# A change to a kernel

A Trainium2 kernel in Tile for eight cores. Each change is traced through the code before it is run; then its result is given, and at the end why.

## The inputs

From the reference program:

~~~python
D_MODEL = 2048
BATCH = 1
SEQ = 256
DEPTH = 1
DIL_PAIRS = ((128, 1), (512, 4), (2048, 16))
N_GROUPS = len(DIL_PAIRS)
A_HEADS = 8
A_HEAD_DIM = 128
A_WIDTH = A_HEADS * A_HEAD_DIM
A_SPAN = 128
A_BLOCK = 128
G_HEADS = 4
G_DK = D_MODEL // 2
G_DV = D_MODEL
G_HK = G_DK // G_HEADS
G_HV = G_DV // G_HEADS
G_RANK = 16
G_TAU = 16.0
G_CHUNK = 64
N_BUCKETS = 32
MAX_DIST = 2048
D_FF = 5632
CONV_W = 3
LN_EPS = 1e-5
ALPHA = (2 * DEPTH) ** 0.25
BETA = (8 * DEPTH) ** -0.25
IN_SIZES = (A_WIDTH,) * (3 * N_GROUPS) + (G_DK, G_DK, G_DV, G_DV, G_RANK, D_MODEL, D_MODEL)
IN_COLS = sum(IN_SIZES)
kernel_name = 'hybrid_dilated_gla_convffn'
_drawn_inputs = setup_float32
def setup_float32(seed: int = 0) -> dict:
    key = jax.random.key(0)
    ks = jax.random.split(key, 20)
    def nrm(k, shape, scale):
        return jax.random.normal(k, shape, jnp.float32) * scale
    L = DEPTH
    return {
        'x': nrm(ks[0], (BATCH, SEQ, D_MODEL), 1.0),
        'w_in': nrm(ks[1], (L, D_MODEL, IN_COLS), D_MODEL ** -0.5),
        'gla_gate_w': nrm(ks[2], (L, G_RANK, G_DK), G_RANK ** -0.5),
        'gla_gate_b': nrm(ks[3], (L, G_DK), 0.1),
        'gla_norm_g': 1.0 + nrm(ks[4], (L, G_HV), 0.02),
        'w_proj_a': nrm(ks[5], (L, A_WIDTH, D_MODEL), A_WIDTH ** -0.5),
        'w_proj_b': nrm(ks[6], (L, G_DV, D_MODEL), G_DV ** -0.5),
        'w_out': nrm(ks[7], (L, D_MODEL, D_MODEL), BETA * D_MODEL ** -0.5),
        'rel_bias': nrm(ks[8], (N_BUCKETS, N_GROUPS * A_HEADS), 0.5),
        'ln1_g': 1.0 + nrm(ks[9], (L, D_MODEL), 0.02),
        'ln1_b': nrm(ks[10], (L, D_MODEL), 0.02),
        'ffn_w_gate': nrm(ks[11], (L, D_MODEL, D_FF), D_MODEL ** -0.5),
        'ffn_w_up': nrm(ks[12], (L, D_MODEL, D_FF), D_MODEL ** -0.5),
        'ffn_conv_w': nrm(ks[13], (L, CONV_W, D_FF), CONV_W ** -0.5),
        'ffn_conv_b': nrm(ks[14], (L, D_FF), 0.02),
        'ffn_w_down': nrm(ks[15], (L, D_FF, D_MODEL), BETA * D_FF ** -0.5),
        'ln2_g': 1.0 + nrm(ks[16], (L, D_MODEL), 0.02),
        'ln2_b': nrm(ks[17], (L, D_MODEL), 0.02),
    }
def setup_float32(seed=0):
    import zlib
    import numpy as np
    out = dict(_drawn_inputs(seed))
    spreads = {}
    factors = {'gla_gate_w': 3.372,
     'gla_gate_b': 8.0,
     'gla_norm_g': 23.999,
     'ln1_g': 2.671,
     'ln1_b': 2.724,
     'ffn_conv_b': 8.0,
     'ln2_g': 8.409,
     'ln2_b': 8.202,
     'rel_bias': 3.457}
    for name, (base, spread) in spreads.items():
        noise = np.random.default_rng([zlib.crc32(name.encode()), seed]).standard_normal(out[name].shape)
        drawn = base * np.exp(spread * noise) if base else spread * noise
        out[name] = __import__('jax').numpy.asarray(drawn.astype(out[name].dtype))
    for name, factor in factors.items():
        out[name] = (out[name] * factor).astype(out[name].dtype)
    return out
def setup_inputs():
    return {k: jnp.asarray(v).astype(jnp.bfloat16) for k, v in setup_float32(0).items()}
~~~

## The kernel

This version passes the check below.

~~~python
import math
import numpy as np
import ml_dtypes
import concourse.bass as bass
from concourse import mybir
BF = mybir.dt.bfloat16
F32 = mybir.dt.float32
AF = mybir.ActivationFunctionType
OP = mybir.AluOpType
AX = mybir.AxisListType
G = [list(range(8))]
ALL = ("core_a", "core_b", "hbm")
ALPHA = 2.0 ** 0.25
EPS = 1e-5
WINDOW = 3.2
EARLY = 5.0
TAILN = 70
NWARM = 6
NFILL = 0
VE_PIN = ()
SC_PIN = ()
bf16 = ml_dtypes.bfloat16
def input_shard_spec():
    return {
        "gla_gate_w": (None, None, ("core_a", "core_b")),
        "gla_gate_b": (None, ("core_a", "core_b")),
        "gla_norm_g": (None, "hbm"),
        "w_proj_a": (None, None, ALL),
        "w_proj_b": (None, None, ALL),
        "w_out": (None, None, ALL),
        "ffn_w_gate": (None, None, ALL),
        "ffn_w_up": (None, None, ALL),
        "ffn_conv_w": (None, None, ALL),
        "ffn_conv_b": (None, ALL),
        "ffn_w_down": (None, ALL, None),
    }
def _bucket(d):
    d = np.asarray(d)
    df = np.maximum(d, 1).astype(np.float32)
    large = 16 + (np.log(df / np.float32(16)) / np.float32(math.log(2048 / 16)) * np.float32(16)).astype(np.int32)
    return np.where(d < 16, d, np.minimum(large, 31))
def _consts():
    eye = np.eye(128, dtype=np.float32)
    hi = np.float32(bf16(ALPHA))
    lo = np.float32(ALPHA) - hi
    glam = np.ones((128, 192), np.float32)
    p = np.arange(128)[:, None] % 64
    glam[:, :64] = p <= np.arange(64)[None, :]
    blk = (np.arange(128)[:, None] // 8 == np.arange(128)[None, :] // 8).astype(np.float32) / 2048
    scan = np.ones((128, 512), np.float32)
    scan[:, ::64] = 0
    t = np.arange(384)
    d = 255 - t
    oh = np.zeros((32, 384), np.float32)
    ok = d >= 0
    oh[_bucket(np.maximum(d, 0))[ok], t[ok]] = 1
    neg = np.zeros((3, 384), np.float32)
    neg[0, ~((d >= 0) & (d <= 128))] = -1e30
    neg[1, ~((d >= 0) & (d % 4 == 0))] = -1e30
    neg[2, ~((d >= 0) & (d % 16 == 0))] = -1e30
    selq = (np.arange(128)[None, :] % 8 == np.arange(8)[:, None]).astype(np.float32)
    pair = np.zeros((8, 8, 128), np.float32)
    for c in range(8):
        pair[c, c // 2 * 2 : c // 2 * 2 + 2] = 1
    def rows(a, n=128):
        r = np.zeros((n, a.shape[1]), np.float32)
        r[: a.shape[0]] = a
        return r
    cb = np.concatenate([eye, eye[::-1], eye * hi, eye * lo, glam, np.ones((128, 128), np.float32), rows(selq)], 1).astype(bf16)
    cf = np.concatenate([blk, scan], 1).astype(np.float32)
    dyn = np.ones((8, 128, 129), np.float32)
    for c in range(8):
        if c % 3 == 0:
            dyn[c, :, 0] = 128.0 ** -0.5
        dyn[c, :, 1:] = rows(pair[c])
    return cb, cf, dyn, oh.astype(bf16), neg
class InOrder:
    def __init__(self, tc, eng, names):
        self._tc, self._eng, self._names = tc, eng, names
    def __getattr__(self, name):
        f = getattr(self._eng, name)
        if name not in self._names:
            return f
        def g(*a, **k):
            return self._tc.keep_in_program_order(f(*a, **k))
        return g
def engines(tc):
    nc = tc.nc
    pe = InOrder(tc, nc.tensor, ("matmul", "transpose"))
    ve = InOrder(tc, nc.vector, VE_PIN)
    sc = InOrder(tc, nc.scalar, SC_PIN)
    return pe, ve, sc, nc.gpsimd, nc.sync
def kernel(tc, ins, outs):
    nc = tc.nc
    pe, ve, sc, gp, sy = engines(tc)
    out = outs[0]
    x = ins["x"][0]
    w_in = ins["w_in"][0]
    cb_np, cf_np, dyn_np, oh_np, neg_np = _consts()
    oh_d = nc.inline_tensor(oh_np, name="c_oh")
    neg_d = nc.inline_tensor(neg_np, name="c_neg")
    cb_d = nc.inline_tensor(cb_np, name="c_bf")
    cf_d = nc.inline_tensor(cf_np, name="c_f32")
    dyn_d = nc.inline_tensor(dyn_np, name="c_dyn")
    wscr = nc.dram_tensor("wscr", [3, 384], BF)
    pid_s = sy.partition_id()
    pid_v = ve.partition_id()
    pid_a = sc.partition_id()
    with (
        tc.sbuf_pool(name="cst", bufs=1) as cp,
        tc.sbuf_pool(name="wts", bufs=1) as wp,
        tc.sbuf_pool(name="reg", bufs=1) as rg,
        tc.sbuf_pool(name="act", bufs=1) as ap_,
        tc.sbuf_pool(name="tmp", bufs=2) as tp,
        tc.psum_pool(name="ps", bufs=8) as pp,
    ):
        def psb(shape, dt=F32, name="ps"):
            return pp.tile(shape, dt, name=name, tag="ps")
        def T(shape, dt, name, tag=None):
            return ap_.tile(shape, dt, name=name, tag=tag or name)
        paced = []
        def wload(dst, src, after=None):
            sz = 1
            for v_ in dst.shape:
                sz *= v_
            run = dst.shape[-1] * 2
            cost = sz * 2 / 330e3 * max(1.0, 512 / run)
            d = sy.dma_start(out=dst, in_=src)
            dep = mybir.DependencyInfo(mybir.DependencyClass.Sync, mybir.DependencyReason.DATA)
            acc = cost
            for c_, nm in reversed(paced):
                if acc >= (WINDOW if 20 <= len(paced) < TAILN else EARLY):
                    tc.add_manual_dep(d.ins, nm, dep, reason="pace")
                    break
                acc += c_
            if after is not None:
                tc.add_manual_dep(d.ins, after.ins.name, dep, reason="hold")
            paced.append((cost, d.ins.name))
        sc.preload_act_table_set("natural_log_exp_and_others")
        x_sb = T([128, 2, 2048], BF, "x_sb", "t8")
        xv = x.rearrange("(t p) f -> p t f", p=128)
        cb = cp.tile([128, 960], BF, name="cb")
        sc.dma_start(out=cb[:, 0:128], in_=cb_d[:, 0:128])
        for q in range(4):
            (sc if q else sy).dma_start(out=x_sb[:, :, q * 512 : (q + 1) * 512], in_=xv[:, :, q * 512 : (q + 1) * 512])
        ident, Jr, aHi, aLo = (cb[:, i * 128 : (i + 1) * 128] for i in range(4))
        glam = cb[:, 512:704]
        ones = cb[:, 704:832]
        selq = cb[0:8, 832:960]
        wr = w_in.rearrange("(j p) c -> p j c", p=128)
        wlow = wr[:, :, 15360:15376]
        wA = rg.tile([128, 16, 256], BF, name="wA", offset=0)
        wVg = rg.tile([128, 16, 272], BF, name="wVg", offset=8192)
        wT1 = rg.tile([128, 16, 640], BF, name="wT1", offset=16896)
        wT2 = rg.tile([128, 16, 512], BF, name="wT2", offset=37376)
        wgr = [wp.tile([128, 8, 256], BF, name=f"wgr{k}") for k in range(2)]
        wma = [wp.tile([128, 8, 256], BF, name=f"wma{k}") for k in range(2)]
        wmb = [wp.tile([128, 8, 256], BF, name=f"wmb{k}") for k in range(2)]
        qoff = (pid_s % 2) * 1024 + (pid_s // 2) * 256 + 9216
        for c in range(4):
            s = slice(4 * c, 4 * c + 4)
            wload(wA[:, s, :], wr[:, s, bass.ds(qoff, 256)])
        for c in range(4):
            s = slice(4 * c, 4 * c + 4)
            wload(wVg[:, s, 0:256], wr[:, s, bass.ds(pid_s * 256 + 11264, 256)])
        wload(wVg[:, :, 256:272], wlow)
        junk = T([128, 512], BF, "junk", "hTa")
        ve.memset(junk[:], 0.0)
        warm = psb([128, 512])
        for _ in range(NWARM):
            pe.matmul(warm[:], lhsT=junk[:, 0:128], rhs=junk[:], start=True, stop=True)
        xT = T([128, 16, 256], BF, "xT")
        qk_ps = psb([128, 2, 256])
        def qk_mm(jc):
            for j in range(4 * jc, 4 * jc + 4):
                for t in range(2):
                    i_ = pe.matmul(qk_ps[:, t, :], lhsT=wA[:, j, t * 128 : (t + 1) * 128], rhs=xT[:, j, :], start=j == 0 and t == 0, stop=j == 15, skip_group_check=True)
            return i_
        for jc in range(4):
            pt = psb([128, 4, 256], BF)
            for j in range(4):
                for t in range(2):
                    pe.transpose(pt[:, j, t * 128 : (t + 1) * 128], x_sb[:, t, (4 * jc + j) * 128 : (4 * jc + j + 1) * 128], ident)
            ve.tensor_copy(xT[:, 4 * jc : 4 * jc + 2, :], pt[:, 0:2])
            xcopy = sc.copy(xT[:, 4 * jc + 2 : 4 * jc + 4, :], pt[:, 2:4])
            if jc:
                qk_mm(jc - 1)
        lastqk = qk_mm(3)
        order = mybir.DependencyInfo(mybir.DependencyClass.NoSync, mybir.DependencyReason.DATA)
        for _ in range(NFILL):
            f_ = pe.matmul(warm[:], lhsT=junk[:, 0:128], rhs=junk[:], start=True, stop=True)
            tc.add_manual_dep(f_.ins, lastqk.ins.name, order, reason="order")
        prow = cp.tile([64, 128], BF, name="prow")
        ve.memset(prow[:], 0.0)
        cf = cp.tile([128, 640], F32, name="cf")
        blk = cf[:, 0:128]
        scanm = cf[:, 128:640]
        oh = T([32, 384], BF, "oh", "p0")
        neg = T([3, 384], F32, "neg", "p1")
        dyn = cp.tile([128, 129], F32, name="dyn")
        scl = dyn[:, 0:1]
        pair = dyn[0:8, 1:129]
        gw = cp.tile([16, 256], BF, name="gw")
        tab = cp.tile([32, 3], BF, name="tab")
        lnsx = cp.tile([128, 1], F32, name="lnsx")
        ve.memset(lnsx[:], math.log(1.0 / 16))
        pairb = cp.tile([8, 128], BF, name="pairb")
        mhalf = cp.tile([128, 1], F32, name="mhalf")
        ve.memset(mhalf[:], -0.5)
        l1g, l1b, cw, cbias = ins["ln1_g"][0], ins["ln1_b"][0], ins["ffn_conv_w"][0], ins["ffn_conv_b"]
        def v128(a):
            return a.rearrange("(j p) -> j p", p=128)
        d_ = sc.dma_start(out=cf[:], in_=cf_d[:, :])
        tc.add_manual_dep(d_.ins, xcopy.ins.name, order, reason="order")
        sc.dma_start(out=gw[:], in_=ins["gla_gate_w"][0])
        sc.dma_start(out=prow[56:58, :], in_=v128(ins["gla_gate_b"][0]))
        sc.dma_start(out=prow[58:60, :], in_=v128(ins["gla_norm_g"][0]))
        sc.dma_start(out=prow[60:62, :], in_=l1g.rearrange("(r j p) -> r j p", p=128, j=2)[bass.ds(pid_a, 1)].rearrange("r j p -> (r j) p"))
        gp.dma_start(out=prow[0:16, :], in_=v128(l1g))
        gp.dma_start(out=prow[16:32, :], in_=v128(l1b))
        gp.dma_start(out=prow[32:47, :], in_=cw[:, 0:640].rearrange("i (b p) -> i b p", p=128))
        gp.dma_start(out=prow[47:50, 0:64], in_=cw[:, 640:704])
        gp.dma_start(out=prow[50:55, :], in_=v128(cbias[0, 0:640]))
        gp.dma_start(out=prow[55:56, 0:64], in_=cbias[0:1, 640:704])
        sc.dma_start(out=dyn[:], in_=dyn_d[bass.ds(pid_a, 1)].rearrange("a b c -> (a b) c"))
        d_ = sc.dma_start(out=cb[:, 128:960], in_=cb_d[:, 128:960])
        tc.add_manual_dep(d_.ins, xcopy.ins.name, order, reason="order")
        gp.dma_start(out=oh[:], in_=oh_d[:, :])
        gp.dma_start(out=neg[:], in_=neg_d[:, :])
        sc.dma_start(out=tab[:], in_=ins["rel_bias"].rearrange("b (g h) -> b g h", g=3)[:, :, bass.ds(pid_a, 1)].rearrange("b g h -> b (g h)"), allow_slow_non_contiguous=True)
        for c in range(8):
            s = slice(2 * c, 2 * c + 2)
            wload(wT1[:, s, :], wr[:, s, bass.ds(pid_s * 1024, 640)])
        for c in range(4):
            s = slice(4 * c, 4 * c + 4)
            wload(wT2[:, s, 0:384], wr[:, s, bass.ds(pid_s * 1024 + 640, 384)])
        for c in range(2):
            s = slice(8 * c, 8 * c + 8)
            wload(wT2[:, s, 384:512], wr[:, s, bass.ds(pid_s * 128 + 8192, 128)])
        lnq = T([8, 4, 256], BF, "lnq", "st")
        for i, nm in enumerate(("ln1_g", "ln1_b", "ln2_g", "ln2_b")):
            sy.dma_start(out=lnq[:, i, :], in_=ins[nm][0].rearrange("(q f) -> q f", q=8))
        xo = T([128, 2, 256], BF, "xo")
        sy.dma_start(out=xo[:], in_=xv[:, :, bass.ds(pid_s * 256, 256)])
        for w_, o_ in ((wgr, 13312), (wma, 15376), (wmb, 17424)):
            for k in range(2):
                wload(w_[k][:], wr[:, 8 * k : 8 * k + 8, bass.ds(pid_s * 256 + o_, 256)])
        wpb = wp.tile([128, 16, 256], BF, name="wpb")
        wpa = wp.tile([128, 8, 256], BF, name="wpa")
        wo = wp.tile([128, 16, 256], BF, name="wo")
        def load_proj(t_, nm, nj, after=None):
            v_ = ins[nm][0].rearrange("(j p) c -> p j c", p=128)
            for k in range(0, nj, 8):
                wload(t_[:, k : k + 8, :], v_[:, k : k + 8, :], after)
        load_proj(wpb, "w_proj_b", 16)
        load_proj(wpa, "w_proj_a", 8)
        gv = ins["ffn_w_gate"][0].rearrange("(j p) c -> p j c", p=128)
        uv = ins["ffn_w_up"][0].rearrange("(j p) c -> p j c", p=128)
        wgu = [rg.tile([128, 16, 512], BF, name="wgu0", offset=0)]
        wd = []
        def gu_piece(h_, u_, k, after=None):
            w_, c0 = ((256, 0), (256, 256), (192, 512))[h_]
            wload(wgu[h_][:, k : k + 4, u_ * w_ : (u_ + 1) * w_], (gv, uv)[u_][:, k : k + 4, c0 : c0 + w_], after)
        def load_wd(after=None):
            wdv = ins["ffn_w_down"][0]
            for kb, nm in enumerate(("wgr0", "wgr1", "wma0", "wma1", "wmb0", "wmb1")):
                rows = 128 if kb < 5 else 64
                t_ = wp.tile([128, 2048], BF, name=f"wd{kb}", tag=nm)
                for p0 in range(0, 128, rows):
                    wload(t_[p0 : p0 + rows, :], wdv[kb * 128 : kb * 128 + rows, :], after)
                wd.append(t_)
        wgu.append(rg.tile([128, 16, 512], BF, name="wgu1", offset=16384))
        wgu.append(rg.tile([128, 16, 384], BF, name="wgu2", offset=32768))
        qk_all = T([128, 8, 512], BF, "qk_all")
        ss_all = T([8, 512], BF, "ss_all")
        yb_all = T([128, 8, 512], BF, "yb_all")
        ya_all = T([128, 8, 256], BF, "ya_all")
        y_all = [T([128, 8, 256], BF, f"y_all{m}") for m in range(2)]
        hg_all = [T([128, 8, 258], BF, f"hg_all{m}") for m in range(2)]
        st_all = T([8, 1024], BF, "st_all")
        hres = T([128, 512], BF, "hres")
        recv0 = yb_all[:, :, 0:256]
        recv1 = [yb_all[:, :, 256 + 128 * m : 384 + 128 * m] for m in range(2)]
        fin_all = [qk_all[:, :, 256 * m : 256 * m + 256] for m in range(2)]
        shared = [qk_all, ss_all, yb_all, ya_all, *y_all, *hg_all, st_all, hres]
        with tc.collective(replica_groups=G, shared_outs=[t[:] for t in shared], sems=17) as cc:
            sems = list(cc.sems)
            def send(dst, src, whole, **kw):
                s = sems.pop(0)
                inc = cc.remote_dma_broadcast_einops(dst, src, remote_sem=s, **kw)
                cc.wait_inc(s, inc, acquire=[whole])
            body(nc, tc, locals())
def body(nc, tc, L):
    pe, ve, sc, gp, sy = engines(tc)
    class N:
        pass
    n = N()
    n.__dict__.update(L)
    psb, T, tp, cp, send = n.psb, n.T, n.tp, n.cp, n.send
    ident, Jr, aHi, aLo, glam, ones, blk, scanm = n.ident, n.Jr, n.aHi, n.aLo, n.glam, n.ones, n.blk, n.scanm
    AGP = "R p f -> S p R f"
    def mm(o, l, r, start, stop):
        return pe.matmul(o, lhsT=l, rhs=r, start=start, stop=stop, skip_group_check=True)
    xT = n.xT
    qk_ps = n.qk_ps
    qk_my = T([128, 2, 256], BF, "qk_my")
    qk_f = T([128, 2], F32, "qk_f")
    ve.tensor_copy(qk_my[:], qk_ps[:])
    ve.tensor_copy(qk_f[:, 0:1], qk_ps[:, 1, 255:256])
    vg_ps = [psb([128, 272]) for _ in range(2)]
    for j in range(16):
        for t in range(2):
            mm(vg_ps[t][:, 0:256], xT[:, j, t * 128 : (t + 1) * 128], n.wVg[:, j, 0:256], j == 0, j == 15)
    for j in range(16):
        for t in range(2):
            mm(vg_ps[t][:, 256:272], xT[:, j, t * 128 : (t + 1) * 128], n.wVg[:, j, 256:272], False, j == 15)
    vg = [T([128, 272], BF, f"vg{t}") for t in range(2)]
    ve.tensor_copy(vg[0][:], vg_ps[0][:])
    sc.copy(vg[1][:], vg_ps[1][:])
    my = T([128, 8, 256], BF, "my", "t8")
    att_ps = {}
    def att_mm(w, i0, cnt, j0, j1):
        if j0 == 0:
            for i in range(0, cnt, 2):
                att_ps[i0 + i] = psb([128, min(2, cnt - i), 256])
        for j in range(j0, j1):
            for i in range(cnt):
                r = mm(att_ps[i0 + i // 2 * 2][:, i % 2, :], w[:, j, i * 128 : (i + 1) * 128], xT[:, j, :], j == 0 and i % 2 == 0, j == 15)
        return r
    def att_out(i0, cnt):
        for i in range(0, cnt, 2):
            k = min(2, cnt - i)
            src, dst = att_ps[i0 + i], my[:, i0 + i : i0 + i + k, :]
            if (i0 + i) % 4 < 2:
                ve.tensor_scalar(dst, src[:], n.scl, None, OP.mult)
            else:
                sc.activation(dst, src[:], AF.Copy, scale=n.scl)
    am = att_mm(n.wT1, 0, 5, 0, 5)
    late = ve.tensor_copy(qk_my[:, 1, 255:256], qk_f[:, 0:1])
    tc.add_manual_dep(late.ins, am.ins.name, mybir.DependencyInfo(mybir.DependencyClass.Sync, mybir.DependencyReason.DATA), reason="hold")
    send(n.qk_all[:], qk_my[:].rearrange("p a b -> p (a b)"), n.qk_all[:], repeat=AGP)
    att_mm(n.wT1, 0, 5, 5, 6)
    ve.tensor_copy(n.pairb[:], n.pair)
    pps = psb([128, 64], BF)
    pe.transpose(pps[:], n.prow[:], ident[0:64, 0:64])
    pc = cp.tile([128, 64], F32, name="pc")
    ve.tensor_copy(pc[:], pps[:])
    for m in range(2):
        for k in range(2):
            ve.tensor_copy(n.hg_all[m][:, :, 256 + k], pc[:, 16 * k : 16 * k + 16].rearrange("p (r o) -> p r o", o=2)[:, :, m])
    wps = psb([3, 384])
    mm(wps[:], n.tab[:], n.oh[:], True, True)
    wrow = T([3, 384], BF, "wrow")
    ve.tensor_tensor(wrow[:], wps[:], n.neg[:], OP.add)
    gp.dma_start(out=n.wscr[:, :], in_=wrow[:])
    Brev = T([128, 3, 256], BF, "Brev")
    wa = n.wscr[:, :]
    gp.dma_start(out=Brev[:], in_=bass.AP(wa.tensor, 0, [[1, 128], [384, 3], [1, 256]]))
    glp = psb([16, 256], BF)
    for t in range(2):
        pe.transpose(glp[:, t * 128 : (t + 1) * 128], vg[t][:, 256:272], ident)
    glT = T([16, 256], BF, "glT")
    ve.tensor_copy(glT[:], glp[:])
    att_mm(n.wT1, 0, 5, 6, 9)
    zp = psb([128, 2, 256])
    for d in range(2):
        mm(zp[:, d, :], n.gw[:, d * 128 : (d + 1) * 128], glT[:], d == 0, True)
    att_mm(n.wT1, 0, 5, 9, 16)
    az = T([128, 2, 256], F32, "az", "A2k")
    mz = T([128, 2, 256], F32, "mz", "B2k")
    for d in range(2):
        sc.activation(az[:, d, :], zp[:, d, :], AF.Abs, bias=pc[:, 56 + d : 57 + d])
        ve.tensor_scalar(mz[:, d, :], zp[:, d, :], pc[:, 56 + d : 57 + d], 0.0, OP.add, OP.min)
    sc.activation(az[:], az[:], AF.Exp, scale=-1.0)
    sc.activation(az[:], az[:], AF.Ln, bias=1.0)
    ve.tensor_tensor(mz[:], mz[:], az[:], OP.subtract)
    cum = T([128, 8, 64], F32, "cum", "C2k")
    ve.tensor_tensor_scan(cum[:].rearrange("p a b -> p (a b)"), scanm, mz[:].rearrange("p a b -> p (a b)"), 0.0, OP.mult, OP.add)
    dl = T([128, 8, 64], F32, "dl", "D2k")
    ve.tensor_tensor(dl[:], cum[:, :, 63:64].to_broadcast([128, 8, 64]), cum[:], OP.subtract)
    E1 = T([128, 2, 256], F32, "E1", "A2k")
    E2 = T([128, 2, 256], F32, "E2", "B2k")
    E3 = dl[:].rearrange("p (d c) b -> p d (c b)", d=2)
    EL = T([128, 8], F32, "EL")
    c16 = 1.0 / 16
    cum2 = cum[:].rearrange("p (d c) b -> p d (c b)", d=2)
    sc.activation(E1[:], cum2, AF.Exp, scale=c16, bias=n.lnsx[:])
    sc.activation(E2[:], cum2, AF.Exp, scale=-c16)
    sc.activation(E3, E3, AF.Exp, scale=c16)
    sc.activation(EL[:], cum[:, :, 63], AF.Exp, scale=c16)
    base = (n.pid_v // 2) * 2
    qsl = n.qk_all[:, bass.ds(base, 1), :]
    ksl = n.qk_all[:, bass.ds(base + 1, 1), :]
    def f3(t_):
        return t_.rearrange("p (o d) c -> p o (d c)", o=1)
    qd = T([128, 2, 256], BF, "qd")
    ki = T([128, 2, 256], BF, "ki")
    ke = T([128, 2, 256], BF, "ke")
    ve.tensor_tensor(f3(qd[:]), qsl, f3(E1[:]), OP.mult)
    ve.tensor_tensor(f3(ki[:]), ksl, f3(E2[:]), OP.mult)
    ve.tensor_tensor(f3(ke[:]), ksl, f3(E3), OP.mult)
    qx = T([128, 2, 3, 64], BF, "qx")
    for d in range(2):
        e1, e2 = EL[:, 4 * d + 1 : 4 * d + 2], EL[:, 4 * d + 2 : 4 * d + 3]
        ve.tensor_scalar(qx[:, d, 0, :], qd[:, d, 128:192], e1, None, OP.mult)
        ve.tensor_scalar(qx[:, d, 1, :], qd[:, d, 192:256], e2, e1, OP.mult, OP.mult)
        ve.tensor_scalar(qx[:, d, 2, :], qd[:, d, 192:256], e2, None, OP.mult)
    att_out(0, 5)
    att_mm(n.wT2, 5, 3, 0, 16)
    att_out(5, 3)
    rcv = n.y_all[0]
    send(rcv[:], my[:], rcv[:], rearrange="R p S f -> S p R f")
    aS0 = T([128, 256], BF, "aS0")
    aS1 = T([128, 128], BF, "aS1")
    gp.memset(aS0[:], 0.0)
    gp.memset(aS1[:], 0.0)
    a0, a1 = psb([128, 256]), psb([128, 128])
    def ch(t_, d, c):
        return t_[:, d, c * 64 : (c + 1) * 64]
    for d in range(2):
        s, e = d == 0, d == 1
        mm(a0[0:64, 0:64], ch(ki, d, 0), ch(qd, d, 0), s, e)
        mm(a0[0:64, 64:128], ch(ke, d, 0), ch(qd, d, 1), False, e)
        mm(a0[0:64, 128:256], ch(ke, d, 0), qx[:, d, 0:2, :], False, e)
        mm(a0[64:128, 64:128], ch(ki, d, 1), ch(qd, d, 1), s, e)
        mm(a0[64:128, 128:192], ch(ke, d, 1), ch(qd, d, 2), False, e)
        mm(a0[64:128, 192:256], ch(ke, d, 1), qx[:, d, 2, :], False, e)
        mm(a1[0:64, 0:64], ch(ki, d, 2), ch(qd, d, 2), s, e)
        mm(a1[0:64, 64:128], ch(ke, d, 2), ch(qd, d, 3), False, e)
        mm(a1[64:128, 64:128], ch(ki, d, 3), ch(qd, d, 3), s, e)
    ve.tensor_tensor(aS0[0:64, 0:192], a0[0:64, 0:192], glam[0:64, :], OP.mult)
    ve.tensor_copy(aS0[0:64, 192:256], a0[0:64, 192:256])
    ve.tensor_tensor(aS0[64:128, 64:256], a0[64:128, 64:256], glam[64:128, :], OP.mult)
    ve.tensor_tensor(aS1[0:64, :], a1[0:64, :], glam[0:64, 0:128], OP.mult)
    ve.tensor_tensor(aS1[64:128, 64:128], a1[64:128, 64:128], glam[64:128, 0:64], OP.mult)
    v8 = psb([128, 2, 128])
    def v8_mm(j0, j1):
        for j in range(j0, j1):
            for t in range(2):
                mm(v8[:, t, :], xT[:, j, t * 128 : (t + 1) * 128], n.wT2[:, j, 384:512], j == 0 and t == 0, j == 15)
    v8_mm(0, 8)
    op_ = psb([128, 2, 256])
    for e in range(2):
        es = slice(e * 128, (e + 1) * 128)
        mm(op_[:, e, :], vg[0][:, es], aS0[:], e == 0, False)
        mm(op_[:, e, 128:256], vg[1][:, es], aS1[:], False, e == 1)
    osq = T([128, 2, 256], BF, "osq")
    sc.activation(osq[:], op_[:], AF.Square)
    v8_mm(8, 16)
    ssp = psb([1, 256])
    for e in range(2):
        mm(ssp[:], ones[:, 0:1], osq[:, e, :], e == 0, e == 1)
    ss = T([1, 2, 256], BF, "ss")
    ve.tensor_copy(ss[:, 0, :], ssp[:])
    ve.tensor_tensor(ss[:, 1, :], ssp[:], ss[:, 0, :], OP.subtract)
    send(n.ss_all[:], ss[:].rearrange("p a b -> p (a b)"), n.ss_all[:], repeat="R p f -> S (R p) f")
    va = [T([128, 384], BF, f"va{t}") for t in range(2)]
    for t in range(2):
        sc.copy(va[t][:, 256:384], v8[:, t, :])
    gr = psb([128, 2, 256])
    def gr_mm(j0, j1):
        for j in range(j0, j1):
            for t in range(2):
                mm(gr[:, t, :], n.wgr[j // 8][:, j % 8, t * 128 : (t + 1) * 128], xT[:, j, :], j == 0 and t == 0, j == 15)
    gr_mm(0, 8)
    qT = [rcv[:, 3 * g, :] for g in range(3)]
    kT = [rcv[:, 3 * g + 1, :] for g in range(3)]
    s0 = psb([128, 3, 128])
    s1a = psb([128, 2, 256])
    s1b = psb([128, 256])
    for g in range(3):
        mm(s0[:, g, :], Jr, Brev[:, g, 128:256], g == 0, False)
        mm(s0[:, g, :], qT[g][:, 0:128], kT[g][:, 0:128], False, True)
    for g in range(3):
        o = s1a[:, g, :] if g < 2 else s1b[:]
        mm(o, Jr, Brev[:, g, :], g != 1, False)
        mm(o, qT[g][:, 128:256], kT[g][:], False, True)
    vp = psb([128, 2, 2, 128], BF)
    for t in range(2):
        for g in range(2):
            pe.transpose(vp[:, t, g, :], rcv[:, 3 * g + 2, t * 128 : (t + 1) * 128], ident)
    mx = T([128, 4], F32, "mx")
    ve.tensor_reduce(mx[:, 0:1], s0[:], AX.XY, OP.max, negate=True)
    ve.tensor_reduce(mx[:, 1:2], s1a[:], AX.XY, OP.max, negate=True)
    ve.tensor_reduce(mx[:, 2:3], s1b[:], AX.X, OP.max, negate=True)
    ve.tensor_tensor(mx[:, 1:2], mx[:, 1:2], mx[:, 2:3], OP.min)
    p0 = T([128, 3, 128], BF, "p0")
    p1 = T([128, 3, 256], BF, "p1")
    sm = T([128, 4], F32, "sm")
    sc.activation(p0[:], s0[:], AF.Exp, bias=mx[:, 0:1], accum_out=sm[:, 0:1])
    sc.activation(p1[:, 0:2, :], s1a[:], AF.Exp, bias=mx[:, 1:2], accum_out=sm[:, 1:2])
    sc.activation(p1[:, 2, :], s1b[:], AF.Exp, bias=mx[:, 1:2], accum_out=sm[:, 2:3])
    for t in range(2):
        sc.copy(va[t][:, 0:256], vp[:, t].rearrange("p g e -> p (g e)"))
    gr_mm(8, 16)
    sg = T([128, 2, 256], F32, "sg", "B2k")
    def sigmoid(dst, src):
        ve.tensor_scalar(dst, src, -80.0, None, OP.max)
        sc.activation(dst, dst, AF.Exp, scale=-1.0)
        sc.activation(dst, dst, AF.Ln, bias=1.0)
        sc.activation(dst, dst, AF.Exp, scale=-1.0)
    sigmoid(sg[:], gr[:])
    ve.tensor_tensor(sm[:, 1:2], sm[:, 1:2], sm[:, 2:3], OP.add)
    ve.reciprocal(sm[:, 0:2], sm[:, 0:2])
    ve.tensor_scalar(p0[:], p0[:], sm[:, 0:1], None, OP.mult)
    ve.tensor_scalar(p1[:], p1[:], sm[:, 1:2], None, OP.mult)
    ve.tensor_tensor(sg[:], sg[:], gr[:], OP.mult)
    gg = T([128, 2, 256], F32, "gg", "A2k")
    for e in range(2):
        ve.scalar_tensor_tensor(gg[:, e, :], op_[:, e, :], pc[:, 58 + e : 59 + e], sg[:, e, :], OP.mult, OP.mult)
    rsp = psb([128, 256])
    mm(rsp[:], n.pairb[:], n.ss_all[:, 0:256], True, False)
    mm(rsp[:], n.pairb[:], n.ss_all[:, 256:512], False, True)
    rst = T([128, 256], F32, "rst")
    epst = cp.tile([128, 1], F32, name="epst")
    ve.memset(epst[:], EPS)
    sc.activation(rst[:], rsp[:], AF.Ln, scale=1.0 / 512, bias=epst[:])
    sc.activation(rst[:], rst[:], AF.Exp, scale=-0.5)
    ybT = T([128, 2, 256], BF, "ybT")
    for e in range(2):
        ybi = ve.tensor_tensor(ybT[:, e, :], gg[:, e, :], rst[:], OP.mult)
    send(n.yb_all[:], ybT[:].rearrange("p a b -> p (a b)"), n.yb_all[:], repeat=AGP)
    n.load_proj(n.wo, "w_out", 16, ybi)
    n.gu_piece(0, 0, 0)
    n.gu_piece(0, 1, 0)
    def mix_mm(ps, w, j0, j1):
        for j in range(j0, j1):
            for t in range(2):
                mm(ps[:, t, :], w[j // 8][:, j % 8, t * 128 : (t + 1) * 128], xT[:, j, :], j == 0 and t == 0, j == 15)
    def mix_out(ps, nm):
        s_ = T([128, 2, 256], F32, "sg" + nm, nm)
        sigmoid(s_[:], ps[:])
        return s_
    ma = psb([128, 2, 256])
    mb = psb([128, 2, 256])
    mix_mm(ma, n.wma, 0, 6)
    pa_, pb_ = psb([128, 3, 256], BF), psb([128, 3, 128], BF)
    for g in range(3):
        pe.transpose(pa_[:, g, 0:128], p0[:, g, :], ident)
        pe.transpose(pa_[:, g, 128:256], p1[:, g, 0:128], ident)
        pe.transpose(pb_[:, g, :], p1[:, g, 128:256], ident)
    pTa, pTb = T([128, 3, 256], BF, "pTa"), T([128, 3, 128], BF, "pTb")
    ve.tensor_copy(pTa[:], pa_[:])
    sc.copy(pTb[:], pb_[:])
    mix_mm(ma, n.wma, 6, 13)
    yp = psb([128, 256])
    for g in range(3):
        gs = slice(g * 128, (g + 1) * 128)
        mm(yp[:], va[0][:, gs], pTa[:, g, :], g == 0, False)
        mm(yp[:, 128:256], va[1][:, gs], pTb[:, g, :], False, g == 2)
    yaT = T([128, 256], BF, "yaT")
    ve.tensor_copy(yaT[:], yp[:])
    send(n.ya_all[:], yaT[:], n.ya_all[:], repeat=AGP)
    mix_mm(ma, n.wma, 13, 16)
    sa = mix_out(ma, "C2k")
    mix_mm(mb, n.wmb, 0, 16)
    sb = mix_out(mb, "D2k")
    lnp = T([128, 4, 256], F32, "lnp")
    for k in range(2):
        lp = psb([128, 2, 256])
        mm(lp[:], n.selq, n.lnq[:, 2 * k : 2 * k + 2, :], True, True)
        sc.activation(lnp[:, 2 * k : 2 * k + 2, :], lp[:], AF.Copy, scale=ALPHA if k == 0 else 1.0)
    ybp = [psb([128, 256]) for _ in range(2)]
    yap = [psb([128, 256]) for _ in range(2)]
    tb = T([128, 2, 256], F32, "tb", "B2k")
    yT = T([128, 2, 256], BF, "yT")
    ybv = n.yb_all[:].rearrange("p r (e t) -> p (r e) t", e=2)
    for m in range(2):
        ms = slice(m * 128, (m + 1) * 128)
        for j in range(16):
            mm(ybp[m][:], n.wpb[:, j, ms], ybv[:, j, :], j == 0, j == 15)
        ve.tensor_tensor(tb[:, m, :], ybp[m][:], sb[:, m, :], OP.mult)
        for j in range(8):
            mm(yap[m][:], n.wpa[:, j, ms], n.ya_all[:, j, :], j == 0, j == 7)
        ve.tensor_tensor(yap[m][:], yap[m][:], sa[:, m, :], OP.mult)
        yi = ve.tensor_tensor(yT[:, m, :], yap[m][:], tb[:, m, :], OP.add)
        send(n.y_all[m][:], yT[:, m, :], n.y_all[m][:], repeat=AGP)
        for k in ((4,), (8, 12))[m]:
            for u_ in range(2):
                n.gu_piece(0, u_, k, yi)
    hp = [psb([128, 256]) for _ in range(2)]
    for o in range(2):
        os_ = slice(o * 128, (o + 1) * 128)
        for t in range(2):
            ts_ = slice(t * 128, (t + 1) * 128)
            mm(hp[o][:, ts_], n.xo[:, t, os_], aHi, t == 0, False)
            mm(hp[o][:, ts_], n.xo[:, t, os_], aLo, False, False)
    for m in range(2):
        for o in range(2):
            os_ = slice(o * 128, (o + 1) * 128)
            for r in range(8):
                mm(hp[o][:], n.wo[:, 2 * r + m, os_], n.y_all[m][:, r, :], False, m == 1 and r == 7)
    hg = T([128, 2, 256], BF, "hg", "qd")
    hb = T([128, 2, 256], BF, "hb", "ki")
    hq = T([128, 2, 256], BF, "hq", "ke")
    for o in range(2):
        hgi = ve.tensor_scalar(hg[:, o, :], hp[o][:], pc[:, 60 + o : 61 + o], None, OP.mult)
        send(n.hg_all[o][:, :, 0:256], hg[:, o, :], n.hg_all[o][:], repeat=AGP)
        sc.copy(hb[:, o, :].rearrange("p (i s a) -> p s i a", i=2, a=16), hp[o][:].rearrange("p (s i a) -> p s i a", i=2, a=16))
        sc.activation(hq[:, o, :], hp[o][:], AF.Square)
    stp = psb([1, 2, 256])
    for o in range(2):
        mm(stp[:, 0, :].rearrange("p (s i a) -> p i s a", i=2, a=16), ones[:, 0:1], hb[:, o, :].rearrange("p (i s a) -> p i s a", i=2, a=16), o == 0, o == 1)
        mm(stp[:, 1, :], ones[:, 0:1], hq[:, o, :], False, o == 1)
    st = T([1, 2, 512], BF, "st")
    stv = stp[:].rearrange("p a b -> p (a b)")
    ve.tensor_copy(st[:, 0, :], stv)
    sti = ve.tensor_tensor(st[:, 1, :], stv, st[:, 0, :], OP.subtract)
    send(n.st_all[:], st[:].rearrange("p a b -> p (a b)"), n.st_all[:], repeat="R p f -> S (R p) f")
    for h_ in (1, 2):
        for u_ in range(2):
            for k in range(0, 16, 4):
                n.gu_piece(h_, u_, k, sti)
    n.load_wd(sti)
    rp = psb([128, 2, 256], BF)
    for i in range(2):
        for o in range(2):
            pe.transpose(rp[:, i, o * 128 : (o + 1) * 128], hb[:, o, i * 128 : (i + 1) * 128], ident)
    hr = T([128, 512], BF, "hr", "pTa")
    sc.copy(hr[:], rp[:].rearrange("p a b -> p (a b)"))
    send(n.hres[:], hr[:], n.hres[:], rearrange="R (S a) f -> S (a R) f")
    ax = T([128, 2, 256], F32, "ax", "B2k")
    axh = T([128, 2, 256], BF, "axh", "p1")
    axl = T([128, 2, 256], BF, "axl", "pTa")
    hTa = T([128, 6, 256], BF, "hTa")
    hT = []
    pend2 = []
    wgu = n.wgu
    for bi, b in enumerate((0, 1, 2, 3, 5, 4)):
        half = b == 5
        P = 64 if half else 128
        two = [psb([128, 258]) for _ in range(1 if half else 2)]
        h_, w_, b0 = b // 2, 192 if b > 3 else 256, b // 2 * 2
        c0 = (b - b0) * 128
        for m in range(2) if half else ():
            for r in range(8):
                for k in range(2):
                    mm(two[0][64 * k : 64 * k + 64, :], wgu[h_][:, 2 * r + m, k * w_ + c0 : k * w_ + c0 + 64], n.hg_all[m][:, r, :], m == 0 and r == 0, m == 1 and r == 7)
        order = [(m, k) for m in range(2) for k in range(2)] if bi == 0 else [(m, k) for k in range(2) for m in range(2)]
        for m, k in () if half else order:
            for r in range(8):
                mm(two[k][:], wgu[h_][:, 2 * r + m, k * w_ + c0 : k * w_ + c0 + 128], n.hg_all[m][:, r, :], m == 0 and r == 0, m == 1 and r == 7)
        if bi == 0:
            stb = psb([128, 2, 256])
            for k in range(2):
                mm(stb[:].rearrange("p a b -> p (a b)"), ones[0:8, :], n.st_all[:, 512 * k : 512 * k + 512], k == 0, k == 1)
            mum2 = T([128, 2, 256], F32, "mum2", "C2k")
            nrs = T([128, 256], F32, "nrs", "D2k")
            mu, m2 = mum2[:, 0, :], mum2[:, 1, :]
            ve.tensor_scalar(mu, stb[:, 0, :], 1.0 / 2048, None, OP.mult)
            ve.tensor_tensor(m2, mu, mu, OP.mult)
            ve.scalar_tensor_tensor(m2, stb[:, 1, :], 1.0 / 2048, m2, OP.mult, OP.subtract)
            sc.activation(m2, m2, AF.Ln, bias=epst[:])
            sc.activation(m2, m2, AF.Exp, scale=-0.5)
            ve.tensor_scalar(nrs[:], m2, -1.0, None, OP.mult)
        if bi == 0:
            axs = tp.tile([128, 4], F32, name="axs")
            axv = tp.tile([128, 8], F32, name="axv")
            for i in range(2):
                scr = tp.tile([128, 256], F32, name="scr", tag="gt")
                sc.activation(scr[:], n.hres[:, i * 256 : (i + 1) * 256], AF.Identity, accum_out=axs[:, i : i + 1])
                scr = tp.tile([128, 256], F32, name="scr", tag="gt")
                sc.activation(scr[:], n.hres[:, i * 256 : (i + 1) * 256], AF.Square, accum_out=axs[:, 2 + i : 3 + i])
        if bi == 2:
            axp = psb([128, 4])
            pe.matmul(axp[:], lhsT=blk, rhs=axs[:], start=True, stop=True)
            ve.tensor_copy(axv[:, 0:4], axp[:])
            ve.tensor_tensor(axv[:, 4:6], axv[:, 0:2], axv[:, 0:2], OP.mult)
            ve.scalar_tensor_tensor(axv[:, 4:6], axv[:, 2:4], EPS, axv[:, 4:6], OP.add, OP.subtract)
            gp.tensor_tensor(axv[:, 6:8], axv[:, 4:6], n.mhalf[:].to_broadcast([128, 2]), OP.pow)
        if half:
            G_ = two[0][0:64, :]
            uq = tp.tile([128, 258], F32, name="uq", tag="gu", bufs=1)[0:64, :]
            sc.copy(uq, two[0][64:128, :])
            U_ = uq
        else:
            G_, U_ = two[0][:], two[1][:]
        gpad = tp.tile([128, 258], F32, name="gpad")
        dd = tp.tile([128, 2], F32, name="dd")
        h_ = hTa[:, b, :].rearrange("p (i t) -> p i t", i=2)
        ve.tensor_copy(dd[0:P, 0:1], G_[:, 257:258])
        ve.scalar_tensor_tensor(G_[:, 0:256], mu[0:P, :], G_[:, 256:257], G_[:, 0:256], OP.mult, OP.subtract)
        ve.tensor_tensor(G_[:, 0:256], G_[:, 0:256], nrs[0:P, :], OP.mult)
        gp.memset(gpad[0:P, 0:2], 0.0)
        sc.activation(gpad[0:P, 2:258], G_[:, 0:256], AF.Identity, bias=dd[0:P, 0:1])
        cwi = [47 + i if half else 32 + 5 * i + b for i in range(3)]
        cwc = [pc[0:P, i : i + 1] for i in cwi]
        ga = G_[:, 0:256]
        sc.activation(ga, gpad[0:P, 2:258], AF.Identity, scale=cwc[2], bias=pc[0:P, 50 + b : 51 + b])
        ve.scalar_tensor_tensor(U_[:, 0:256], mu[0:P, :], U_[:, 256:257], U_[:, 0:256], OP.mult, OP.subtract)
        ve.tensor_tensor(U_[:, 0:256], U_[:, 0:256], nrs[0:P, :], OP.mult)
        def second(P=P, ga=ga, gpad=gpad, cwc=cwc, U_=U_, h_=h_):
            ve.scalar_tensor_tensor(ga, gpad[0:P, 1:257], cwc[1], ga, OP.mult, OP.add)
            ve.scalar_tensor_tensor(ga, gpad[0:P, 0:256], cwc[0], ga, OP.mult, OP.add)
            gs = tp.tile([128, 256], F32, name="gs", tag="gs")
            si = sc.activation(gs[0:P, :], ga, AF.Silu)
            def third():
                for i in range(2):
                    tv = [q.rearrange("p (s i a) -> p i s a", i=2, a=16)[:, i] for q in (U_[:, 0:256], gs[0:P, :])]
                    ve.scalar_tensor_tensor(h_[0:P, i, :].rearrange("p (s a) -> p s a", a=16), tv[0], U_[:, 257:258], tv[1], OP.add, OP.mult)
                if P == 64:
                    sc.copy(h_[64:128], h_[0:64])
            return si, third
        if pend2:
            last, t3 = pend2.pop()()
            t3()
        pend2.append(second)
        hT.append((b, P, h_))
    last, t3 = pend2.pop()()
    t3()
    for i in range(2):
        t_ = tp.tile([128, 256], F32, name="lnt", tag="gt")
        ve.scalar_tensor_tensor(t_[:], n.hres[:, i * 256 : (i + 1) * 256], axv[:, i : i + 1], lnp[:, 0, :], OP.subtract, OP.mult)
        ve.scalar_tensor_tensor(ax[:, i, :], t_[:], axv[:, 6 + i : 7 + i], lnp[:, 1, :], OP.mult, OP.add)
        ve.tensor_copy(axh[:, i, :], ax[:, i, :])
        ve.tensor_tensor(axl[:, i, :], ax[:, i, :], axh[:, i, :], OP.subtract)
    pl = sc.preload_act_table_set("natural_log_exp_and_others")
    tc.add_manual_dep(pl.ins, last.ins.name, mybir.DependencyInfo(mybir.DependencyClass.NoSync, mybir.DependencyReason.DATA), reason="table")
    part = T([128, 1, 8, 256], BF, "part", "t8")
    A2A = "R (S a) (q f) -> S (a q) R f"
    fps, sts, sps = [], [], []
    def fsum(i, rc, k):
        if k == 0:
            fp = psb([128, 256])
            fps.append(fp)
            mm(fp[:], ident, axh[:, i, :], True, False)
            mm(fp[:], ident, axl[:, i, :], False, False)
        w_ = 256 // len(rc)
        for r in range(8):
            mm(fps[i][:, k * w_ : (k + 1) * w_], ident, rc[k][:, r, :], False, r == 7)
        if k == len(rc) - 1:
            s_ = tp.tile([128, 2], F32, name="lns")
            sts.append(s_)
            scr = tp.tile([128, 256], F32, name="scr", tag="gt")
            sc.activation(scr[:], fps[i][:], AF.Square, accum_out=s_[:, 1:2])
            ve.tensor_reduce(s_[:, 0:1], fps[i][:], AX.X, OP.add)
    def finish1(i):
        sp = psb([128, 2])
        sps.append(sp)
        pe.matmul(sp[:], lhsT=blk, rhs=sts[i][:], start=True, stop=True)
    def finish(i):
        fp, sp = fps[i], sps[i]
        v = tp.tile([128, 2], F32, name="lnv")
        ve.tensor_scalar(v[:, 0:1], sp[:, 0:1], sp[:, 0:1], sp[:, 1:2], OP.mult, OP.subtract)
        sc.activation(v[:, 1:2], v[:, 0:1], AF.Ln, scale=-1.0, bias=epst[:])
        sc.activation(v[:, 1:2], v[:, 1:2], AF.Exp, scale=-0.5)
        t_ = tp.tile([128, 256], F32, name="lnt", tag="gt")
        ve.scalar_tensor_tensor(t_[:], fp[:], sp[:, 0:1], lnp[:, 2, :], OP.subtract, OP.mult)
        fo = T([128, 256], BF, f"fo{i}")
        ve.scalar_tensor_tensor(fo[:], t_[:], v[:, 1:2], lnp[:, 3, :], OP.mult, OP.add)
        return fo
    def deliver(i, fo):
        ov = n.out[0].rearrange("(r i a) (q f) -> i (a q) r f", r=8, i=2, q=8)
        step = 64 if i else 128
        for p0 in range(0, 128, step):
            ps_ = slice(p0, p0 + step)
            send(n.fin_all[i][ps_], fo[ps_, :], n.fin_all[i][ps_], repeat=AGP)
            sy.dma_start(out=ov[i][ps_], in_=n.fin_all[i][ps_])
    def down(ps, i, c, idx):
        kb, P, h_ = hT[idx]
        r = slice(0, 128) if P == 128 else slice(64 * (c % 2), 64 * (c % 2) + 64)
        mm(ps[:], h_[r, i, :], n.wd[kb][r, :].rearrange("p (q f) -> p q f", q=8)[:, :, c * 64 : (c + 1) * 64], idx == 0, idx == 5)
    ps4 = [psb([128, 8, 64]) for _ in range(4)]
    for idx in range(6):
        for c in range(4):
            down(ps4[c], 0, c, idx)
    for c in range(4):
        (ve.tensor_copy if c % 2 == 0 else sc.copy)(part[:, 0, :, c * 64 : (c + 1) * 64], ps4[c][:])
    send(n.recv0, part[:, 0].rearrange("p q f -> p (q f)"), n.recv0, rearrange=A2A, sizes={"q": 8, "a": 16})
    pc1 = T([128, 2, 8, 128], BF, "pc1", "xT")
    for k in range(2):
        two = [psb([128, 8, 64]) for _ in range(2)]
        for idx in range(6):
            for c in range(2):
                down(two[c], 1, 2 * k + c, idx)
        for c in range(2):
            (ve.tensor_copy if c == 0 else sc.copy)(pc1[:, k, :, c * 64 : (c + 1) * 64], two[c][:])
        send(n.recv1[k], pc1[:, k].rearrange("p q f -> p (q f)"), n.recv1[k], rearrange=A2A, sizes={"q": 8, "a": 16})
    fsum(0, [n.recv0], 0)
    fsum(1, n.recv1, 0)
    finish1(0)
    fsum(1, n.recv1, 1)
    deliver(0, finish(0))
    finish1(1)
    deliver(1, finish(1))
~~~

## The check

Each version is built for the chip and then run in the instruction-level simulator with its race detector on. The run must end, and the outputs must be finite and agree with the reference within bounds. A version can fail by a data race, a semaphore race, a deadlock, NaN or inf, wrong values, a read of memory that it has not written, or a refusal by the build. The simulator fills memory that was never written with NaN and refuses most reads of bytes that still belong to an earlier tile. Tile gives a tile its slot at its first write; tiles of one tag take their slots in the order in which the code first writes them, while other ready work may be reordered; a deadlock over slots is found when the kernel is built.

## Change 1, to the kernel above

~~~diff
--- before.py
+++ after.py
@@ -718,36 +718,30 @@
     tc.add_manual_dep(pl.ins, last.ins.name, mybir.DependencyInfo(mybir.DependencyClass.NoSync, mybir.DependencyReason.DATA), reason="table")
     part = T([128, 1, 8, 256], BF, "part", "t8")
     A2A = "R (S a) (q f) -> S (a q) R f"
-    fps, sts, sps = [], [], []
-    def fsum(i, rc, k):
-        if k == 0:
-            fp = psb([128, 256])
-            fps.append(fp)
-            mm(fp[:], ident, axh[:, i, :], True, False)
-            mm(fp[:], ident, axl[:, i, :], False, False)
-        w_ = 256 // len(rc)
-        for r in range(8):
-            mm(fps[i][:, k * w_ : (k + 1) * w_], ident, rc[k][:, r, :], False, r == 7)
-        if k == len(rc) - 1:
-            s_ = tp.tile([128, 2], F32, name="lns")
-            sts.append(s_)
-            scr = tp.tile([128, 256], F32, name="scr", tag="gt")
-            sc.activation(scr[:], fps[i][:], AF.Square, accum_out=s_[:, 1:2])
-            ve.tensor_reduce(s_[:, 0:1], fps[i][:], AX.X, OP.add)
-    def finish1(i):
-        sp = psb([128, 2])
-        sps.append(sp)
-        pe.matmul(sp[:], lhsT=blk, rhs=sts[i][:], start=True, stop=True)
-    def finish(i):
-        fp, sp = fps[i], sps[i]
-        v = tp.tile([128, 2], F32, name="lnv")
-        ve.tensor_scalar(v[:, 0:1], sp[:, 0:1], sp[:, 0:1], sp[:, 1:2], OP.mult, OP.subtract)
-        sc.activation(v[:, 1:2], v[:, 0:1], AF.Ln, scale=-1.0, bias=epst[:])
-        sc.activation(v[:, 1:2], v[:, 1:2], AF.Exp, scale=-0.5)
+    nblk = cp.tile([128, 128], F32, name="nblk")
+    gp.tensor_scalar(nblk[:], blk, -1.0, None, OP.mult)
+    def square(dst, src):
+        scr = tp.tile([128, 256], F32, name="scr", tag="gt")
+        sc.activation(scr[:, 0 : src.shape[-1]], src, AF.Square, accum_out=dst)
+    def stat(nm):
+        return cp.tile([128, 1], F32, name=nm)
+    def stats(sums, sqs):
+        sp = psb([128, 4])
+        for lhs, cols, at in ((blk, sums, 0), (nblk[:], sums, 1), (blk, sqs, 2)):
+            for q, c_ in enumerate(cols):
+                pe.matmul(sp[:, at : at + 1], lhsT=lhs, rhs=c_[:], start=at == 0 and q == 0, stop=at == 2 and q == len(cols) - 1, skip_group_check=True)
+        return sp
+    def finish(i, f, sp):
+        v = tp.tile([128, 1], F32, name="lnv")
+        rs = tp.tile([128, 1], F32, name="lnr")
+        m_ = tp.tile([128, 3], F32, name="lnm")
+        ve.tensor_copy(m_[:], sp[:, 0:3])
+        ve.tensor_scalar(v[:], m_[:, 0:1], m_[:, 1:2], m_[:, 2:3], OP.mult, OP.add)
+        gp.tensor_scalar(rs[:], v[:], EPS, -0.5, OP.add, OP.pow)
         t_ = tp.tile([128, 256], F32, name="lnt", tag="gt")
-        ve.scalar_tensor_tensor(t_[:], fp[:], sp[:, 0:1], lnp[:, 2, :], OP.subtract, OP.mult)
+        ve.scalar_tensor_tensor(t_[:], f, m_[:, 0:1], lnp[:, 2, :], OP.subtract, OP.mult)
         fo = T([128, 256], BF, f"fo{i}")
-        ve.scalar_tensor_tensor(fo[:], t_[:], v[:, 1:2], lnp[:, 3, :], OP.mult, OP.add)
+        ve.scalar_tensor_tensor(fo[:], t_[:], rs[:], lnp[:, 3, :], OP.mult, OP.add)
         return fo
     def deliver(i, fo):
         ov = n.out[0].rearrange("(r i a) (q f) -> i (a q) r f", r=8, i=2, q=8)
@@ -756,30 +750,55 @@
             ps_ = slice(p0, p0 + step)
             send(n.fin_all[i][ps_], fo[ps_, :], n.fin_all[i][ps_], repeat=AGP)
             sy.dma_start(out=ov[i][ps_], in_=n.fin_all[i][ps_])
-    def down(ps, i, c, idx):
+    def down(ps, i, c, idx, start, stop):
         kb, P, h_ = hT[idx]
         r = slice(0, 128) if P == 128 else slice(64 * (c % 2), 64 * (c % 2) + 64)
-        mm(ps[:], h_[r, i, :], n.wd[kb][r, :].rearrange("p (q f) -> p q f", q=8)[:, :, c * 64 : (c + 1) * 64], idx == 0, idx == 5)
+        mm(ps[:], h_[r, i, :], n.wd[kb][r, :].rearrange("p (q f) -> p q f", q=8)[:, :, c * 64 : (c + 1) * 64], start, stop)
     ps4 = [psb([128, 8, 64]) for _ in range(4)]
     for idx in range(6):
         for c in range(4):
-            down(ps4[c], 0, c, idx)
+            down(ps4[c], 0, c, idx, idx == 0, idx == 5)
     for c in range(4):
         (ve.tensor_copy if c % 2 == 0 else sc.copy)(part[:, 0, :, c * 64 : (c + 1) * 64], ps4[c][:])
     send(n.recv0, part[:, 0].rearrange("p q f -> p (q f)"), n.recv0, rearrange=A2A, sizes={"q": 8, "a": 16})
     pc1 = T([128, 2, 8, 128], BF, "pc1", "xT")
+    f0 = T([128, 256], F32, "f0", "A2k")
+    hx = next(i for i, h_ in enumerate(hT) if h_[1] == 64)
+    rest = [i for i in range(6) if i != hx]
     for k in range(2):
         two = [psb([128, 8, 64]) for _ in range(2)]
-        for idx in range(6):
-            for c in range(2):
-                down(two[c], 1, 2 * k + c, idx)
         for c in range(2):
-            (ve.tensor_copy if c == 0 else sc.copy)(pc1[:, k, :, c * 64 : (c + 1) * 64], two[c][:])
+            down(two[c], 1, 2 * k + c, hx, True, False)
+        for c in range(2):
+            for idx in rest:
+                down(two[c], 1, 2 * k + c, idx, False, idx == rest[-1])
+        sc.copy(pc1[:, k, :, 0:64], two[0][:])
+        if k == 0:
+            ve.tensor_copy(pc1[:, k, :, 64:128], two[1][:])
+            ve.tensor_reduce(f0[:], n.recv0.rearrange("p r f -> p f r"), AX.X, OP.add)
+            ve.tensor_tensor(f0[:], f0[:], ax[:, 0, :], OP.add)
+        else:
+            ve.tensor_copy(pc1[:, k, 0:4, 64:128], two[1][:, 0:4])
+            sc.copy(pc1[:, k, 4:8, 64:128], two[1][:, 4:8])
         send(n.recv1[k], pc1[:, k].rearrange("p q f -> p (q f)"), n.recv1[k], rearrange=A2A, sizes={"q": 8, "a": 16})
-    fsum(0, [n.recv0], 0)
-    fsum(1, n.recv1, 0)
-    finish1(0)
-    fsum(1, n.recv1, 1)
-    deliver(0, finish(0))
-    finish1(1)
-    deliver(1, finish(1))
+    s0_, q0_ = stat("s0_"), stat("q0_")
+    scr = tp.tile([128, 256], F32, name="scr", tag="gt")
+    sc.activation(scr[:], f0[:], AF.Identity, accum_out=s0_[:])
+    square(q0_[:], f0[:])
+    fp = psb([128, 256])
+    mm(fp[:], ident, axh[:, 1, :], True, False)
+    mm(fp[:], ident, axl[:, 1, :], False, False)
+    s1_, q1_ = [], []
+    def half1(k):
+        ks = slice(128 * k, 128 * k + 128)
+        for r in range(8):
+            mm(fp[:, ks], ident, n.recv1[k][:, r, :], False, k == 1 and r == 7)
+        s1_.append(stat(f"s1{k}"))
+        q1_.append(stat(f"q1{k}"))
+        square(q1_[k][:], fp[:, ks])
+        ve.tensor_reduce(s1_[k][:], fp[:, ks], AX.X, OP.add)
+    half1(0)
+    sp0 = stats([s0_], [q0_])
+    deliver(0, finish(0, f0[:], sp0))
+    half1(1)
+    deliver(1, finish(1, fp[:], stats(s1_, q1_)))
~~~

### Trace

1. Hunks in order.
- `fsum`, `finish1` and the old `finish` go, with tag `lns`. New: `nblk` (pool `cst`), `square` (tag `gt`), `stat` tiles in `cst`, `stats` (a PSUM tile `[128,4]`), and a `finish` with tiles `lnv`, `lnr`, `lnm`; Ln/Exp is replaced by `gp.tensor_scalar(... OP.add, OP.pow)`.
- `down` takes explicit start and stop.
- `f0` is added on tag `A2k`. The second token half runs the 64-row block first, then five full blocks per column piece. The `pc1` copies are split anew, and `recv0` is summed on VectorE.
- The tail uses one PSUM tile `fp` for half 1, read after each `recv1` piece.

2. Space. Rows are padded to 32 bytes.
- `reg` ends at 37376+16384 = 53760. `wts` is 24576+8192+4096+8192 = 45056. `cst` is about 6432.
- `act`: the 8 KiB items `t8`, `xT`, `qk_all`, `yb_all`, the `y_all` pair and the four 2k tags give 49152; `hg_all` 8256; `ya_all` and `lnp` 8192; `hTa` 3072; everything smaller about 29632; in all about 98304.
- `tmp` is about 7584.
- The sum is 211136, against about 208 KiB, or about 212800.
- Added: `nblk` 512, six stats at 32 = 192, and `lnr` plus `lnm` twice = 128, less `lns` 64. That is +768, giving 211904, which leaves about 900 bytes. It fits on this count; `f0` needs 1024 bytes in a 2048-byte slot.

3. Shared slots. `A2k` was held by `az`, `E1` and `gg`; the last reader of `gg` is the `ybT` multiply, far earlier. `ax` on `B2k` is now also read by `ve.tensor_tensor(f0[:], f0[:], ax[:, 0, :], OP.add)`; no later tile asks for `B2k`. `pc1` still follows `xT`, whose last reads are the mix matmuls.

4. The reordered `down`. `hT` is filled for b = 0,1,2,3,5,4, so the entry with P=64 has index 4: `hx` = 4, `rest` = [0,1,2,3,5].
- For k=0, c=0: rows 0:64 of `wd[5]`, start True, whole bank (8·64 fp32 = 2 KiB). For c=1: rows 64:128 into the other bank, start True. Five full matmuls follow into `two[0]` with stop at index 5, then five into `two[1]`.
- For k=1 the column pieces are 2 and 3, and `c % 2` picks rows 0:64 and 64:128 again.
- Each bank receives all six blocks once, with one start.
- Could the two row tiles collide? They write different banks, since each is its own PSUM tile; the Trainium skill's PSUM page names the danger only for row tiles in one bank. The full-array matmuls that follow use both row halves, and MATMULs complete in program order per that page.
- Rows 64:128 of the half block come from `sc.copy(h_[64:128], h_[0:64])`.

5. Copies at k=1: `ve.tensor_copy(pc1[:, k, 0:4, 64:128], two[1][:, 0:4])` and `sc.copy(pc1[:, k, 4:8, 64:128], two[1][:, 4:8])` read one bank from two engines. Is that a collision? The skill's PSUM page counts read against read as one on real silicon. Both accesses are to one PSUM tile, and Tile serializes same-bank pairs from two engines within a tensor. The same protection covers `square` against `tensor_reduce` on `fp`. The three pieces of `pc1[:, k]` cover columns 0:64, and 64:128 for q 0:4 and 4:8: complete before the send.

6. `ve.tensor_reduce(f0[:], n.recv0.rearrange("p r f -> p f r"), AX.X, OP.add)` reads [128,256,8] bf16 into fp32. Who orders it after arrival? `send(n.recv0, ...)` stands earlier in the code, with `cc.wait_inc(s, inc, acquire=[whole])` on that same view. Could VectorE, held there, starve another core? Each core's `recv0` send depends only on work before this reduce, so every such wait can be met. The later `recv1` writes land in columns 256:512 of `yb_all`; this read covers 0:256 of each r, so the bytes are disjoint.

7. Semaphores. Sends before the tail: qk, my, ss, yb, ya, two y, two hg, st, hres = 11. Tail: `recv0`, two `recv1`, fin 0, two fin 1 = 6. Total 17 = `sems=17`.

8. `fp`. `axh` with start True covers all 256 columns, `axl` adds, and `half1(0)` adds eight matmuls to columns 0:128 with stop False throughout. `square` and `tensor_reduce` then read 0:128 before any stop. Is a read of an open group harmful? The PSUM page allows a synchronised mid-group read and says `last_mm` has no observable effect; `mm` also passes `skip_group_check=True`. `half1(1)` adds columns 128:256 with no start, so their set bits still accumulate onto `ax`. `finish(1)` reads the whole tile afterwards.

9. `stats`. Half 0: three matmuls to columns 0, 1, 2; only the first has start, so the bits of columns 1 and 2 are clear and they overwrite. Half 1: column 0 gets q=0 with start and q=1 accumulating; columns 1 and 2 do likewise without start. `m_` copies columns 0:3; column 3 stays unread. All operands are fp32 in SBUF, N=1.

10. Arithmetic. `blk` holds 1/2048 over groups of 8 partitions, so column 0 is mean, column 1 is −mean and column 2 the mean square. `v` = mean·(−mean)+mean square, which is the variance; `rs` = (v+EPS)^−0.5. The base is positive barring gross rounding, so NaN is not expected. The scalar pointers are fp32 in SBUF, and GpSimd touches SBUF only (`v`, `rs`, `blk`, `nblk`). Pow on GpSimd already appears as `gp.tensor_tensor(..., OP.pow)`; the skill does not say whether its scalar form differs, which leaves a small residue of doubt.

11. Half 0 now uses fp32 `ax` in place of the `axh`+`axl` split, adding bf16 pieces in fp32: no loss. `s0_` sums `f0` through Identity with `accum_out`, and `q0_` through Square. Ln and Exp are gone from the tail, and Identity, Square and Copy are filler functions in any set.

12. Slots. PSUM after `ps4` (4) and both pairs (4) is eight; `fp`, `sp0` and the last `sp` reuse `ps4` slots, whose readers are the `part` copies. Tag `gt` runs scr, scr, scr, lnt, scr, lnt on two slots. Each scr has one writer and no reader, and lnt(0) ends at `fo0`; PE's order `half1(0)`, `sp0`, `half1(1)` waits on none of the later ones. No cycle appears.

13. Weighing. Nothing followed through to a failure. The riskiest new access is the mid-group read of `fp[:, 0:128]` followed by more matmuls in the same bank; Tile's same-bank ordering and the `False` start in `half1` close it. Residual doubt lies in the tight space and in the scalar pow on GpSimd. The forecast is that the version passes.

Verdict before the run: it passes the check (chance of passing: 84 in 100).

### Result

The version was refused by the build.

~~~text
AssertionError: tensor_scalar on nc.gpsimd: op0=add and op1=pow must each be one of bypass, add, subtract, mult, max, min, is_equal, is_gt, is_ge, is_le, is_lt, the Pool engine's TENSOR_SCALAR op set (neuron-cc: NCC_IXCG966 "Instruction engine check failed (Pool)"; a bit-vector op pair is a Vector-engine-only form there, NCC_IBIR766). not_equal and the bit-vector ops run on nc.vector.tensor_scalar; divide, pow, mod and abs_max on neither engine's tensor_scalar
~~~

## Trying a fix

The build rejects the opcode pair of one instruction. In `finish`, `gp.tensor_scalar(rs[:], v[:], EPS, -0.5, OP.add, OP.pow)` asks for op0=add and op1=pow. The printed Pool set holds add but not pow, and the message rules pow out of VectorE's `tensor_scalar` too, so moving the line to `ve` would not help. Step 10 doubted the scalar form without settling it. The accepted pow is the `gp.tensor_tensor` over `axv[:, 4:6]` with `n.mhalf`, a tile holding -0.5. A repair has to supply (v+EPS)^-0.5 without a scalar pow: an add of `EPS` to `v`, then the tensor form with `n.mhalf`. That keeps Ln and Exp out of the tail, as the change intended. The other new `gp.tensor_scalar`, for `nblk`, uses only mult, which is listed; no other scalar pow is printed.

~~~diff
--- before.py
+++ after.py
@@ -738,5 +738,6 @@
         ve.tensor_copy(m_[:], sp[:, 0:3])
         ve.tensor_scalar(v[:], m_[:, 0:1], m_[:, 1:2], m_[:, 2:3], OP.mult, OP.add)
-        gp.tensor_scalar(rs[:], v[:], EPS, -0.5, OP.add, OP.pow)
+        ve.tensor_scalar(v[:], v[:], EPS, None, OP.add)
+        gp.tensor_tensor(rs[:], v[:], n.mhalf[:], OP.pow)
         t_ = tp.tile([128, 256], F32, name="lnt", tag="gt")
         ve.scalar_tensor_tensor(t_[:], f, m_[:, 0:1], lnp[:, 2, :], OP.subtract, OP.mult)
~~~

Pow now stands in the tensor form that the build already accepts, with three fp32 operands of shape [128,1] in SBUF, and the add is a listed op on VectorE. Tile orders the add before the pow, and no tile is added, so the count of 211904 bytes stays. The refusal came before any simulation, so a hidden fault in the tight space, the reordered `down` or the open-group reads may still show. Each was followed without a failure, so a pass is likely. Chance of passing: 83 in 100.

The patched version passed the check.

The run confirms that `EPS` added on VectorE, followed by the Pool tensor power with `n.mhalf`, builds and stays within bounds; the patched version was not run on a chip. The patch cures the fault for the check. Nothing of the change is given up, at the price of one more VectorE instruction per `finish`. `EPS` could also be added to `m_[:, 2:3]` before the variance. No hunk was tested alone.

## Why change 1 failed

The rule comes from the build: an ALU op is legal only where the instruction that carries it lists it, and `pow` has no place in a `tensor_scalar` on Pool or VectorE. Before the change the final `finish` formed its power from Ln and Exp activations, and the one power on Pool, for `axv`, used the tensor form, so no line met this rule.

On a chip. The build refuses this version, so no program exists and nothing reaches a chip.

The trace in hindsight. Step 10 reached the line and let it go. It took `gp.tensor_tensor(..., OP.pow)` as precedent and carried the scalar form as "a small residue of doubt". What went unchecked was whether one instruction's op set carries over to another.

The code held a hint. The first kernel fills `mhalf` with -0.5 and broadcasts it with `n.mhalf[:].to_broadcast([128, 2])` only to feed a Pool `tensor_tensor` power, and it adds EPS beforehand on VectorE. An immediate exponent in `tensor_scalar` would have been the shorter way, so the detour suggested that this form was not available. It was not proof, but it deserved more weight than a residue.

The recounts hold: 17 sends in step 7, 768 added bytes in step 2, index 4 for `hx` in step 4. The first build stopped before any of the trace's other conclusions could be run. The patched version keeps the reordered `down`, the open-group reads of `fp` and the added tiles, and it passed with them together.

To carry over. When a change puts an ALU op such as `pow` into an instruction that the kernel has not yet used it in on that engine, check the op set of that instruction on that engine; acceptance of the op in Pool `tensor_tensor` does not carry over to `tensor_scalar`.
